# A change to a kernel

A Trainium2 kernel in Tile. Each change is traced through the code before it is run; then its result is given, and at the end why.

## The inputs

From the reference program:

~~~python
D_MODEL = 2048
BATCH = 1
SEQ = 1024
DEPTH = 1
DEC_BATCH = 8
DEC_SEQ = 1
PAST_LEN = 512
PAGE_SIZE = 128
BRANCH = D_MODEL // 4
MIX = 4 * BRANCH
H_DIFF = 4
DQK = BRANCH // (2 * H_DIFF)
DV = 2 * DQK
Q_BLOCK = 128
R_HEAD = 64
H_RWKV = BRANCH // R_HEAD
W_LORA = 64
A_LORA = 64
V_LORA = 32
N_SHIFT = 3 * BRANCH + W_LORA + A_LORA
DECAY_SCALE = 0.6065306597
LNX_EPS = 64e-5
M_HEADDIM = 64
H_MAMBA = BRANCH // M_HEADDIM
M_GROUPS = 2
M_STATE = 128
M_CONV = 4
CONV_CH = BRANCH + 2 * M_GROUPS * M_STATE
SSD_CHUNK = 128
H_X = 4
D_X = BRANCH // H_X
N_MEM = 256
RMS_EPS = 1e-5
IN_SIZES = (BRANCH, BRANCH, BRANCH, BRANCH, N_SHIFT, BRANCH, BRANCH, CONV_CH, H_MAMBA, BRANCH, BRANCH)
N_IN = 8 * BRANCH + N_SHIFT + CONV_CH + H_MAMBA
kernel_name = 'hymba_diff_rwkv7_mamba2_memory_step'
_first_inputs = setup_inputs
_narrow_inputs = setup_inputs
~~~

The reference program's inputs, by name, type and shape:

~~~text
x_prompt: float32 [1, 1024, 2048]
x_sample: float32 [8, 1, 2048]
cache_diff_k: float32 [1, 40, 128, 4, 2, 64]
cache_diff_v: float32 [1, 40, 128, 4, 128]
cache_mem_k: float32 [1, 8, 256, 4, 128]
cache_mem_v: float32 [1, 8, 256, 4, 128]
state_rwkv_shift: float32 [1, 8, 1664]
state_rwkv: float32 [1, 8, 8, 64, 64]
state_conv: float32 [1, 8, 3, 1024]
state_ssm: float32 [1, 8, 8, 64, 128]
page_table: int32 [8, 4]
mem_prompt: float32 [1, 256, 2048]
norm_g: float32 [1, 2048]
w_in: float32 [1, 2048, 6792]
w_out: float32 [1, 2048, 2048]
lam_q1: float32 [1, 64]
lam_k1: float32 [1, 64]
lam_q2: float32 [1, 64]
lam_k2: float32 [1, 64]
subln_g: float32 [1, 128]
shift_mu: float32 [1, 1664]
w0: float32 [1, 512]
w_up: float32 [1, 64, 512]
a0: float32 [1, 512]
a_up: float32 [1, 64, 512]
k_k: float32 [1, 512]
k_a: float32 [1, 512]
r_k: float32 [1, 8, 64]
lnx_g: float32 [1, 512]
lnx_b: float32 [1, 512]
vres_0: float32 [0, 512]
vres_a: float32 [0, 512, 32]
vres_b: float32 [0, 32, 512]
conv_w: float32 [1, 4, 1024]
conv_b: float32 [1, 1024]
dt_bias: float32 [1, 8]
a_log: float32 [1, 8]
d_skip: float32 [1, 8]
gnorm_g: float32 [1, 512]
mem_norm_g: float32 [1, 2048]
w_mk: float32 [1, 2048, 512]
w_mv: float32 [1, 2048, 512]
final_g: float32 [2048]
~~~

## The kernel

This version passes the check below. Parts that the changes do not touch are left out, as marked.

~~~python
import math
from contextlib import ExitStack, contextmanager
import numpy as np
import concourse.bass as bass
import concourse.tile as tile
import concourse.bacc as bacc
from concourse import mybir
from concourse.bass_utils import run_bass_kernel_spmd
F32 = mybir.dt.float32
F32R = mybir.dt.float32r
I32 = mybir.dt.int32
AF = mybir.ActivationFunctionType
# ... lines 13 to 19 left out
G = 344
NG = 3
KT = 16
KP = 4
RMS_EPS = 1e-5
# ... lines 25 to 28 left out
OFF = dict(dq=0, dk=512, dv=1024, dg=1536, rs=2048, rg=3712, mz=4224, mxbc=4736, mdt=5760, xq=5768, xg=6280)
# ... lines 30 to 37 left out
def constants():
# ... lines 39 to 47 left out
    for n in (1, 2, 4, 8, 16):
# ... lines 49 to 51 left out
        mt = (a // (2 * n) == b // (2 * n)) & (b % (2 * n) >= n) & (a % (2 * n) < n)
# ... lines 53 to 58 left out
    c["le"] = (p[:, None] <= p[None, :])
    c["gt"] = (p[:, None] > p[None, :])
    c["ones"] = np.ones((128, 128))
# ... lines 62 to 68 stand in the diff
            o += c[k].shape[1]
        tables.append(np.ascontiguousarray(np.concatenate([np.asarray(c[k], np.float32) for k in names], 1)))
    return tables, off
RWKV_CONST = ("gmask", "m1", "eye64", "mt", "bones", "ind2", "reset")
CST, COFF = constants()
# ... lines 74 to 91 left out
class Stream:
# ... lines 93 to 95 left out
    def __call__(self):
        saved = self.tc.cur_priority
        self.tc.cur_priority = self.p
# ... lines 99 to 104 stand in the diff
        nc = self.nc
        pool = lambda n, b, **k: ctx.enter_context(tc.tile_pool(name=n, bufs=b, **k))
        self.hi = Stream(tc, 1_000)
        tc.cur_priority = 4_000_000
        self.now = 0.0
        self.events = {}
        self.dram = pool("dram", 1, space=DRAM)
        self.cp = pool("cp", 1)
        self.hp = pool("hp", 1)
        self.wp = pool("wp", 2)
        self.ev = pool("ev", 5)
        self.pj = pool("pj", 1, space=PSUM)
        self.pb = pool("pb", 3, space=PSUM)
# ... lines 118 to 131 left out
        self.svB = d("svB", [6, 32, 128])
        self.syB = d("syB", [64, 64])
# ... lines 134 to 139 stand in the diff
        self.ssA = d("ssA", [32, 2])
        self.svX = d("svX", [32, 128])
    def ps(self, name="mx", ring=None):
        ring = self.ring if ring is None else ring
        return (self.p2 if ring else self.pb).tile([128, 512], F32, name=name, tag="mx")
    def mm(self, out, lhsT, rhs, start, stop):
        cols = 1
        for n in out.shape[1:]:
            cols *= n
        f = 1.0 if lhsT.shape[0] > 64 else 0.5 if out.shape[0] > 64 else 0.4
        self.now += max(0.03, cols * f * 4 / 2400)
        self.nc.tensor.matmul(out, lhsT=lhsT, rhs=rhs, start=start, stop=stop)
    def tp(self, out, in_, ident):
        self.now += max(0.03, in_.shape[0] * 4 / 2400 / 2)
        self.nc.tensor.transpose(out, in_, ident)
    def mark(self, name):
        self.events[name] = self.now
    def have(self, name, delay=0.0):
        return name in self.events and self.now >= self.events[name] + delay
    def wait(self, name, delay=0.0):
        while not self.have(name, delay):
            yield None
    def rsqrt(self, pool, x, out, n, P=128, tag="nw"):
# ... lines 163 to 171 left out
    def powm(self, out, x, n, P=128):
        self.nc.gpsimd.tensor_tensor(out, x, self.mhalf[:P, :n], op=ALU.pow)
# ... lines 174 to 177 left out
        r = PROW[name] + j
        return self.pt[:, r:r + n]
# ... lines 180 to 204 stand in the diff
        self.cwh = d[:, 4:44]
        nc.vector.tensor_scalar(self.cwh, self.parn("conv_w", 0, 40), 0.5, None, op0=ALU.mult)
# ... lines 207 to 232 left out
        mm = cp.tile([128, 3, 8], F32, name="mm")
        nc.vector.tensor_copy(out=mm.rearrange("p a b -> p (a b)"), in_=lq[:, 256:280])
        nc.scalar.activation(mm[:, 0, :], mm[:, 0, :], AF.Exp)
        nc.vector.tensor_scalar(mm[:, 0, :], mm[:, 0, :], -1.0, None, op0=ALU.mult)
# ... lines 237 to 250 stand in the diff
        n = min(128, g * G + G - a)
# ... lines 252 to 286 stand in the diff
        hh = self.hp.tile([128, G], F32R, name=f"hh_{kt}_{g}", tag=f"hh{kt}_{g}")
        hl = self.hp.tile([128, G], F32R, name=f"hl_{kt}_{g}", tag=f"hl{kt}_{g}")
        if gain is None:
            nc.scalar.copy(hh, src)
            nc.vector.tensor_tensor(hl, src, hh.bitcast(F32), op=ALU.subtract)
        else:
            nc.scalar.activation(hh, src, AF.Copy, scale=gain)
            nc.vector.scalar_tensor_tensor(hl, src, gain, hh.bitcast(F32), op0=ALU.mult, op1=ALU.subtract)
# ... lines 295 to 330 stand in the diff
                    nc.tensor.matmul(a, lhsT=mh[:, q], rhs=wh, start=st, stop=False)
# ... lines 332 to 362 stand in the diff
    def load_piece(self, i):
        src, c0, m, kp = self.plan[i]
        if self.large and i % len(KO_OUT) == 0:
            raw = self.large()
            self.nc.sync.dma_start(out=raw, in_=src[:, c0:c0 + m].rearrange("(k p) c -> p k c", p=128))
            for n, k in enumerate(KO_OUT):
# ... lines 369 to 375 stand in the diff
    def split_piece(self, i):
        if i >= len(self.plan):
            return
        nc, m = self.nc, self.plan[i][2]
        raw = self.raw.pop(i)
        hi = self.wp.tile([128, KP, 128], F32R, name="whi", tag="whi")
        if m == 8:
            nc.vector.memset(raw[:, :, 8:32], 0.0)
            nc.scalar.copy(hi[:, :, :32], raw[:, :, :32])
            nc.vector.tensor_tensor(hi[:, :, 32:40], raw[:, :, :8], hi[:, :, :8].bitcast(F32), op=ALU.subtract)
            self.split[i] = hi, None
            return
        lo = self.wp.tile([128, KP, 128], F32R, name="wlo", tag="wlo")
        nc.scalar.copy(hi, raw)
        nc.vector.tensor_tensor(lo, raw, hi.bitcast(F32), op=ALU.subtract)
        self.split[i] = hi, lo
# ... lines 392 to 399 left out
    def block(self, src, c0, groups, evac, ko):
        nc = self.nc
        acc = {g: self.pj.tile([128, 512], F32, name=f"acc{g}", tag=f"pj{(g + self.turn) % 3}") for g in groups}
        for kp in ko:
            hi, lo = self.piece(src, c0, kp)
            for g in groups:
                for k in range(KP):
                    kt = kp * KP + k
                    a, b = self.hh[kt, g], self.hl[kt, g]
                    for x, y in ((hi, a), (hi, b), (lo, a)):
                        nc.tensor.matmul(acc[g][:, :G], lhsT=x[:, k, :], rhs=y,
                                         start=kp == ko[0] and k == 0 and x is hi and y is a,
                                         stop=kp == ko[-1] and k == KP - 1 and x is lo)
                        self.now += G / 2400
                        yield True
                if kp == ko[-1]:
                    evac(self, g, acc[g][:, :G])
    def block_dt(self):
        nc, c0 = self.nc, OFF["mdt"]
        acc = {g: self.pj.tile([128, 512], F32, name=f"acc{g}", tag=f"pj{(g + self.turn) % 3}") for g in range(NG)}
        for kp in KO_IN:
            hi = self.piece(self.I["w_in"], c0, kp)[0]
            for g in range(NG):
                for k in range(KP):
                    kt = kp * KP + k
# ... lines 425 to 429 left out
        for g in range(NG):
            e = self.ev.tile([128, G + 3], F32, name="evd", tag="ev")[:8, :G]
            f = self.ev.tile([128, G + 3], F32, name="evd", tag="ev")[:8, :G]
            nc.scalar.copy(e, acc[g][:8, :G])
# ... lines 434 to 440 stand in the diff
    def step_acc(self):
        if self.acc is None:
            return False
        try:
            return bool(next(self.acc))
# ... lines 446 to 452 stand in the diff
        while self.lanes or K.spawn or (all_acc and self.acc is not None):
            moved = False
            for g in K.spawn:
                self.lanes.append([g, K.now])
            K.spawn.clear()
            for lane in self.lanes:
                if lane[1] <= K.now:
                    try:
                        r = next(lane[0])
                    except StopIteration:
                        self.lanes.remove(lane)
                        moved = True
                        break
                    if r is not None:
# ... lines 467 to 473 stand in the diff
            assert idle < 10000, "no lane can go on"
            later = [lane[1] for lane in self.lanes if lane[1] > K.now]
            K.now = min(later + [K.now + 0.5])
class EvPlain:
    def __init__(self, dst, scale=1.0):
        self.dst, self.scale = dst, scale
# ... lines 480 to 498 left out
        nc.scalar.activation(e, p, AF.Copy, scale=K.omu[:, j:j + 1])
# ... lines 500 to 544 left out
        nc.scalar.activation(t, p, AF.Tanh, scale=0.5)
# ... lines 546 to 556 left out
        nc.scalar.activation(t, p, AF.Tanh, scale=0.5)
# ... lines 558 to 560 left out
def bc(ap, n):
    return ap.unsqueeze(len(ap.shape)).to_broadcast(list(ap.shape) + [n])
# ... lines 563 to 565 left out
    ps = lambda name: K.ps(name, 1)
# ... lines 567 to 579 left out
    sq = P.tile([128, nb, n], F32, name="ksq", tag=f"ksq{n}")
# ... lines 581 to 592 left out
        pb = ps("p_kb")
# ... lines 594 to 618 left out
class Rwkv:
    NB, UNITS = 2, 16
# ... lines 621 to 628 stand in the diff
        self.u = {}
    TWO = ("nl", "tm", "rn", "gst4", "bon128")
    def tile(self, shape, dt, name, tag, bufs=None):
        return self.pool.tile(shape, dt, name=name, tag=tag, bufs=2 if tag in self.TWO else 1)
    def lanes(self):
        return [self.products(), self.elements(), self.norm()]
    def elements(self):
        K, nc, P, nb = self.K, self.K.nc, self, self.NB
        N, J = nb * 128, nb * 2
        yield from K.wait(f"rs{RS_A[-1]}", 6.0)
        for it in range(self.UNITS):
            b0, t0 = it // 8 * nb, it % 8 * 128
            if it == 8:
                yield from K.wait(f"rs{RS_B[-1]}", 6.0)
# ... lines 643 to 645 left out
            if it:
                yield from K.wait(f"b_v{it - 1}")
# ... lines 648 to 660 left out
            if it:
                yield from K.wait(f"b_s{it - 1}")
# ... lines 663 to 677 left out
    def products(self):
        K, nc, P, nb, S = self.K, self.K.nc, self, self.NB, self.S
        N, J = nb * 128, nb * 2
        ps = lambda name: K.ps(name, 0)
        m1 = K.c("m1").unsqueeze(1).to_broadcast([128, J, 64])
        gm = K.c("gmask").unsqueeze(1).to_broadcast([128, J, 128])
        e64 = K.c("eye64").unsqueeze(1)
        mt = K.c("mt").rearrange("p (l t) -> p l t", l=4)
        for it in range(self.UNITS):
            b0 = it // 8 * nb
            yield from K.wait(f"b_e{it}", 3.0)
            ar, bk, pe, v, bon = self.u.pop(it)
            gs = P.tile([128, 2, J, 128], F32, name="gs", tag="gs")
            at = P.tile([128, J, 64], F32, name="at", tag="at")
# ... lines 692 to 768 left out
            if it:
                yield from K.wait(f"b_n{it - 1}")
# ... lines 771 to 825 left out
    def norm(self):
        K, nc, P, nb = self.K, self.K.nc, self, self.NB
        for it in range(self.UNITS):
            yield from K.wait(f"b_s{it}", 1.0)
# ... lines 830 to 846 left out
    st = P.tile([128, 3, nh], F32, name="gst", tag=f"gst{nh}")[:rows]
# ... lines 848 to 850 left out
    sq = P.tile([128, nh, 64], F32, name="gsq", tag=f"gsq{nh}")[:rows]
# ... lines 852 to 872 left out
        def tile(self, shape, dt, name, tag, bufs=None):
            return P.tile(shape, dt, name=name, tag=tag)
# ... lines 875 to 895 left out
    rows = P.tile([128, 2, 128], F32, name="srow", tag="srow")
# ... lines 897 to 931 left out
        nc.vector.tensor_tensor(t, bc(sa, 64), vb(5), op=ALU.mult)
# ... lines 933 to 962 left out
def mamba_dt(K, PD, P):
# ... lines 964 to 980 left out
    nc.scalar.activation(u, u, AF.Exp, scale=-1.0)
# ... lines 982 to 991 left out
    nc.vector.tensor_scalar(u, u, 2.0, None, op0=ALU.mult)
# ... lines 993 to 1025 stand in the diff
            K.mm(p[:, g * 128:g * 128 + 128], lhsT=xb[:, g, :], rhs=xb[:, 2 + g, :], start=True, stop=True)
        gm = P.tile([128, 2, 128], F32, name="gm", tag="gm")
        nc.vector.tensor_tensor(gm, p[:, :256].rearrange("p (g t) -> p g t", g=2),
                                K.c("le").unsqueeze(1).to_broadcast([128, 2, 128]), op=ALU.mult)
        r84 = r8.rearrange("p (g h) t -> p g h t", g=2)
        nc.vector.tensor_tensor(r84, r84, gm.unsqueeze(2).to_broadcast([128, 2, 4, 128]), op=ALU.mult)
# ... lines 1032 to 1038 left out
        xt = P.tile([128, 8, 64], F32, name="xdt", tag="xdt")
        nc.vector.tensor_tensor(xt, pv, bc(d1, 64), op=ALU.mult)
        y = P.tile([128, 8, 64], F32, name="my", tag="my")
        nc.vector.tensor_tensor(y, pv, bc(K.dsk, 64), op=ALU.mult)
# ... lines 1043 to 1049 left out
        nc.scalar.copy(flat(bt), p[:, :256])
        yield 1.5
        p = K.ps("p_yd", 1)
# ... lines 1053 to 1058 stand in the diff
            K.mm(p[:, g * 256:g * 256 + 256], lhsT=xb[:, 2 + g, :], rhs=flat(St[:, 4 * g:4 * g + 4, :]),
                             start=True, stop=True)
# ... lines 1061 to 1069 left out
        nc.vector.tensor_tensor(flat(St), flat(St), p, op=ALU.add)
# ... lines 1071 to 1074 left out
        nc.vector.tensor_tensor(flat(y), flat(y), p, op=ALU.mult)
        sq = P.tile([128, 512], F32, name="mysq", tag="xdt")
        ss = P.tile([128, 2], F32, name="myss", tag="myss", bufs=2)
        nc.scalar.activation(sq, flat(y), AF.Square, accum_out=ss[:, 0:1])
# ... lines 1079 to 1108 left out
    xs = P.tile([128, 8, 8], F32, name="smx", tag="smx")
# ... lines 1110 to 1115 left out
    rows = P.tile([64, 128], F32, name="smr", tag="smr")
# ... lines 1117 to 1125 left out
    sc = P.tile([128, 4], F32, name="ssc", tag="ssc")
# ... lines 1127 to 1141 left out
    ss = []
    for k in range(4):
        ss.append(P.tile([128, 8, 128], F32, name="sms", tag="sms", bufs=4))
# ... lines 1145 to 1171 left out
    sq = P.tile([128, 4, 8], F32, name="smq", tag="smq")
# ... lines 1173 to 1183 left out
def mixer_a(K, P):
    nc = K.nc
    for h in range(4):
        yield from K.wait(f"dq{h}", 6.0)
# ... lines 1188 to 1192 left out
        for t, src in ((k2, K.sA[4 + h]), (q2, K.sA[h])):
# ... lines 1194 to 1215 left out
        ss = P.tile([128, 3, 8], F32, name="ass", tag="ass")
        def scores(i):
# ... lines 1218 to 1237 left out
            for c in range(2):
                nc.scalar.activation(e[:, c, :nk], e[:, c, :nk], AF.Exp, bias=m[:, c, 0:1], accum_out=z[:, c:c + 1])
            nc.vector.reciprocal(z, z)
# ... lines 1241 to 1247 stand in the diff
                p = K.ps("p_kv", 1)
# ... lines 1249 to 1302 left out
    nc, I, O = K.nc, K.I, K.O
# ... lines 1304 to 1310 left out
    rows = P.tile([96, 128], F32, name="sar", tag="sar")
    nc.scalar.copy(rows, p[:96, :128])
    nc.sync.dma_start(out=K.svA, in_=rows)
    for i, on in ((32, "k_sample"), (64, "v_sample")):
# ... lines 1315 to 1326 left out
    nc.vector.tensor_scalar(pt[:, 1, :], pt[:, 0, :], 128.0, K.c("pidx"), op0=ALU.mult, op1=ALU.add)
# ... lines 1328 to 1330 left out
    sc = P.tile([128, 4, 64], F32, name="sasc", tag="sasc")
    ahead = []
# ... lines 1333 to 1357 left out
    nc.scalar.activation(e, e, AF.Exp, bias=m[:, 1:2], accum_out=m[:, 2:3])
    nc.vector.reciprocal(m[:, 3:4], m[:, 2:3])
    nc.vector.tensor_scalar(e, e, m[:, 3:4], None, op0=ALU.mult)
    cb = P.tile([64, 32], F32, name="sacb", tag="sacb")
# ... lines 1362 to 1370 left out
    ahead = []
# ... lines 1372 to 1393 left out
    sq = P.tile([128, 32], F32, name="saq", tag="saq")
# ... lines 1395 to 1401 left out
    nc.vector.scalar_tensor_tensor(o, o, K.sub8, rr, op0=ALU.mult, op1=ALU.mult)
# ... lines 1403 to 1440 left out
            o = P.tile([128, 256], F32, name="xo", tag="xo", bufs=2)
# ... lines 1442 to 1444 left out
    nc, I = K.nc, K.I
# ... lines 1446 to 1452 left out
    rows = P.tile([32, 128], F32, name="sxr", tag="sxr")
    nc.scalar.copy(rows, p[:32, :128])
    nc.sync.dma_start(out=K.svX, in_=rows)
    sc = P.tile([128, 2, 32], F32, name="sxsc", tag="sxsc")
    ahead = []
# ... lines 1458 to 1490 left out
    ahead = []
# ... lines 1492 to 1511 left out
class EvOut:
    def __init__(self, cb, xo, ss, done, fg=None, late=0.0):
        self.cb, self.xo, self.ss, self.done, self.fg, self.late = cb, xo, ss, done, fg, late
    def __call__(self, K, g, p):
        e = K.ev.tile([128, G + 3], F32, name="evy", tag="ev")[:, :G]
        K.nc.scalar.copy(e, p)
        K.spawn.append(self.rows(K, g, e))
    def rows(self, K, g, e):
        nc, cb = K.nc, self.cb
        yield 2.0 + self.late
        q = K.ps("p_out", g % 2)
        for k in range(3):
            n = self.xo(g, k, cb)[1]
            K.tp(q[:n, k * 128:k * 128 + 128], e[:, k * 128:k * 128 + n], K.id)
        for k in range(3):
            xt, n = self.xo(g, k, cb)
            nc.vector.tensor_tensor(xt, xt, q[:n, k * 128:k * 128 + 128], op=ALU.add)
            nc.scalar.activation(q[:n, k * 128:k * 128 + 128], xt, AF.Square, accum_out=self.ss[:n, 3 * g + k, cb:cb + 1])
            if self.fg is not None:
                nc.vector.tensor_tensor(xt, xt, self.fg(cb)[:n], op=ALU.mult)
        self.done[g] += 1
# ... lines 1533 to 1539 left out
def output(K, D):
    nc, I = K.nc, K.I
    PC = 256
    with K.tc.tile_pool(name="op", bufs=1) as P:
        ss = P.tile([128, 9, 16], F32, name="oss", tag="oss")
        sr = P.tile([128, 9, 2], F32, name="osr", tag="osr")
        done = [0] * NG
        kts = [kp * KP + k for kp in KO_OUT for k in range(KP)]
        rows = {(g, k): K.x_rows(g, k) for g in range(NG) for k in range(3)}
        xo = {}
# ... lines 1550 to 1553 left out
                    xo[g, k] = P.tile([128, 2048], F32, name=f"xo_{g}_{k}", tag="xo", bufs=6)
# ... lines 1555 to 1558 left out
        D.run([residual()], all_acc=True)
# ... lines 1560 to 1585 left out
        fg, fin = [], []
        def finish():
            yield 8.0
            for g in range(2):
                while done[g] < 16:
# ... lines 1591 to 1607 stand in the diff
            for j in range(2048 // PC):
                t = K.hp.tile([128, G], F32, name=f"fg_{j}", tag=f"hh{kts[j]}_0")[:, :PC]
                nc.sync.dma_start(out=t, in_=I["final_g"][:, j * PC:j * PC + PC].to_broadcast([128, PC]))
                fg.append(t)
                for k in range(3):
                    src, n = rows[2, k]
                    t = K.hp.tile([128, G], F32, name=f"xo_2_{k}", tag=slots.pop(0))[:, :PC]
                    for p0, r, ap in src:
                        nc.sync.dma_start(out=t[p0:p0 + r], in_=ap[:, j * PC:j * PC + PC])
                    xo[2, k].append(t)
# ... lines 1618 to 1624 stand in the diff
                yield from K.block(I["w_out"], cb * 128, [2], EvOut(cb, tokens, ss, done, gain, 4.0 if cb < 2 else 0.0),
                                   KO_OUT)
                K.turn += 1
        D.acc = blocks()
        D.run([last_group()], all_acc=True)
# ... lines 1630 to 1642 left out
RS_A, RS_B = (12, 0, 1, 4, 5, 8, 9), (2, 3, 6, 7, 10, 11)
ORDER = ([(n, j) for j in range(4) for n in ("dk", "dv", "dq")] + [("rs", j) for j in RS_A] + [("xq", j) for j in range(4)] +
         [("rs", j) for j in RS_B] + [("mdt", 0)] + [("mxbc", j) for j in range(8)] + [("mz", j) for j in range(4)] +
         [(n, j) for n in ("rg", "xg", "dg") for j in range(4)])
KO_IN = [0, 1, 2, 3]
KO_OUT = [1, 2, 3, 0]
def projections(K):
    W = K.I["w_in"]
    allg = list(range(NG))
    gates = {"rg": (4, "b"), "dg": (0, "a"), "xg": (12, "x")}
    evac = dict(dk=lambda j: EvPlain(K.sA[4 + j]), dv=lambda j: EvPlain(K.sA[8 + j]), dq=lambda j: EvPlain(K.sA[j], 0.125),
                mxbc=EvConv, mz=lambda j: EvSilu(K.sg[j]), xq=lambda j: EvPlain(K.sX[j], 128 ** -0.5), rs=EvShift)
    def ready(*names):
# ... lines 1656 to 1664 stand in the diff
        if name == "mdt":
            yield from K.block_dt()
        else:
            if name in gates:
                o, m = gates[name]
                yield from ready(m, "s" + m)
# ... lines 1671 to 1677 stand in the diff
    yield from K.wait("xq3", 6.0)
    with pool("xap") as P:
        a, b = mixer_x(K, P, (0, 1)), mixer_x(K, P, (2, 3))
        for _ in range(200):
            for g in (a, b):
                r = next(g, "end")
                if r != "end":
                    yield r / 2
    K.mark("x")
    with pool("sxp") as P:
        yield from samples_x(K, P)
    K.mark("sx")
    yield from K.wait(f"rs{RS_B[-1]}", 2.0)
    with pool("so") as P:
        yield from shift_out(K, P)
    yield 20.0
    with pool("sbp") as P:
        yield from samples_b(K, P)
    K.mark("sb")
def lane_dt(K, P, P2):
    K.dt = yield from mamba_dt(K, P, P2)
def lane_m(K):
    yield from K.wait("mz3", 6.0)
    with K.tc.tile_pool(name="mmp", bufs=1, side="right") as P:
        yield from mixer_m(K, P, K.dt)
def lane_s(K):
    with K.tc.tile_pool(name="sap", bufs=1) as P:
        yield from samples_a(K, P)
    K.mark("sa")
    with K.tc.tile_pool(name="mmr", bufs=1) as P:
        yield from samples_m(K, P, K.dt)
def step(ctx, tc, I, O):
    K = Kern(ctx, tc, I, O)
    pool = lambda n: tc.tile_pool(name=n, bufs=1)
# ... lines 1712 to 1728 stand in the diff
        ("mem_k", (256, 512), (1, 1, 256, 4, 128)), ("mem_v", (256, 512), (1, 1, 256, 4, 128)),
# ... lines 1730 to 1734 left out
def layout(inputs):
# ... lines 1736 to 1754 left out
    r["small"] = np.concatenate([a[n].reshape(1, -1) for n in (
# ... lines 1756 to 1762 stand in the diff
    arrays = layout(inputs)
    nc = bacc.Bacc("TRN2", target_bir_lowering=False, num_devices=1)
    I = {k: nc.dram_tensor("in_" + k, v.shape, mybir.dt.from_np(v.dtype), kind="ExternalInput").ap()
         for k, v in arrays.items()}
    O = {n: nc.dram_tensor("out_" + n, s, F32, kind="ExternalOutput").ap() for n, s, _ in OUTS}
# ... lines 1768 to 1772 left out
~~~

## The check

Each version is built for the chip and then run in the instruction-level simulator with its race detector on. The run must end, and the outputs must be finite and agree with the reference within bounds. A version can fail by a data race, a semaphore race, a deadlock, NaN or inf, wrong values, a read of memory that it has not written, or a refusal by the build. The simulator fills memory that was never written with NaN and refuses most reads of bytes that still belong to an earlier tile. Tile gives a tile its slot at its first write; tiles of one tag take their slots in the order in which the code first writes them, while other ready work may be reordered; a deadlock over slots is found when the kernel is built.

## Change 1, to the kernel above

~~~diff
--- before.py
+++ after.py
@@ -62,7 +62,7 @@
     c["pidx"] = p[:, None]
     c["reset"] = np.tile((t % 64 != 0), (128, 4))
     tables, off = [], {}
-    for t, names in enumerate((("ident", "le", "gt", "ones", "pidx"), RWKV_CONST)):
+    for t, names in enumerate((("ident",), ("le", "gt", "ones", "pidx"), RWKV_CONST)):
         o = 0
         for k in names:
             off[k] = (t, o, c[k].shape[1])
@@ -99,6 +99,12 @@
         yield
         self.p = self.tc.cur_priority
         self.tc.cur_priority = saved
+COLS = 4
+XBUFS, WARM = 10, 20
+FINCB, AHEAD = 3, 4
+XL = [1] * 12 + [2] * 4
+X_WAIT = 8.0, 6.0, 3.0
+FIRST, FIRST_G = 2, [0]
 class Kern:
     def __init__(self, ctx, tc, I, O):
         self.ctx, self.tc, self.nc, self.I, self.O = ctx, tc, tc.nc, I, O
@@ -134,6 +140,7 @@
         self.syB2 = d("syB2", [64, 64])
         self.svM = d("svM", [64, 128])
         self.sdM = d("sdM", [3, 8, 8])
+        self.sda = d("sda", [64, 128])
         self.srM = d("srM", [8, 2, 4, 2, 128])
         self.syM = d("syM", [64, 64])
         self.svA = d("svA", [96, 128])
@@ -180,25 +187,28 @@
     def c(self, name):
         t, o, n = COFF[name]
         return self.cst[t][:, o:o + n]
-    def setup(self, su):
+    def setup_columns(self, su):
         nc, I, cp = self.nc, self.I, self.cp
-        self.cst = [cp.tile([128, CST[0].shape[1]], F32, name="cst"), None]
+        self.cst = [cp.tile([128, CST[i].shape[1]], F32, name=f"cst{i}") for i in range(2)] + [None]
         nc.scalar.dma_start(out=self.cst[0], in_=I["cst0"])
         self.id = self.c("ident")
-        pr = su.tile([128, 128], F32, name="pr")
+        pr = su.tile([128, 128], F32, name="pr", tag="pr")
         nc.gpsimd.memset(pr, 0.0)
         nc.scalar.dma_start(out=pr[:NPROW, :], in_=I["params"])
-        lq = su.tile([128, 280], F32, name="lq")
-        nc.scalar.dma_start(out=lq, in_=I["small"].to_broadcast([128, 280]))
-        st = su.tile([128, 128], F32, name="st")
-        nc.scalar.dma_start(out=st[:104, :], in_=I["state_rwkv_shift"].rearrange("b (j c) -> (b j) c", c=128))
-        sc = su.tile([128, 2, 128], F32, name="sc")
-        nc.scalar.dma_start(out=sc[:96], in_=I["state_conv"].rearrange("(h b) t (j c) -> (b t j) h c", h=2, c=128))
-        nc.scalar.dma_start(out=self.O["conv_sample"][:, 0:2, :], in_=I["state_conv"][:, 1:3, :])
         self.pt = cp.tile([128, 128], F32, name="pt")
         p = self.ps("p_pt", 1)
         nc.tensor.transpose(p[:, :128], pr, self.id)
         nc.vector.tensor_copy(out=self.pt, in_=p[:, :128])
+    def setup(self, su):
+        nc, I, cp = self.nc, self.I, self.cp
+        nc.gpsimd.dma_start(out=self.cst[1], in_=I["cst1"])
+        lq = su.tile([128, 280], F32, name="lq", tag="lq")
+        nc.gpsimd.dma_start(out=lq, in_=I["small"].to_broadcast([128, 280]))
+        st = su.tile([128, 128], F32, name="st", tag="pr")
+        nc.gpsimd.dma_start(out=st[:104, :], in_=I["state_rwkv_shift"].rearrange("b (j c) -> (b j) c", c=128))
+        sc = su.tile([128, 280], F32, name="sc", tag="lq")[:, :256].rearrange("p (h c) -> p h c", h=2)
+        nc.gpsimd.dma_start(out=sc[:96], in_=I["state_conv"].rearrange("(h b) t (j c) -> (b t j) h c", h=2, c=128))
+        nc.gpsimd.dma_start(out=self.O["conv_sample"][:, 0:2, :], in_=I["state_conv"][:, 1:3, :])
         d = cp.tile([128, 66], F32, name="der")
         self.kah = d[:, 0:4]
         nc.vector.tensor_scalar(self.kah, self.parn("k_a", 0, 4), 0.5, None, op0=ALU.mult)
@@ -237,14 +247,16 @@
         self.negA, self.dtb, self.dsk = mm[:, 0, :], mm[:, 1, :], mm[:, 2, :]
         self.rawB = cp.tile([128, 13, 9], F32, name="rawB")
         self.rawM = cp.tile([128, 8, 11], F32, name="rawM")
-    def rms_rows(self, pool, xt, rows, tag):
+    def rms_rows(self, pool, halves, rows, tag):
         nc = self.nc
-        sq = pool.tile([128, 2048], mybir.dt.bfloat16, name="sq", tag=tag + "sq", bufs=1)
-        ss = pool.tile([128, 2], F32, name="ss", tag=tag + "ss", bufs=2)
-        nc.scalar.activation(sq[:rows], xt[:rows], AF.Square, accum_out=ss[:rows, 0:1])
-        nc.vector.tensor_scalar(ss[:rows, 0:1], ss[:rows, 0:1], 1.0 / 2048, RMS_EPS, op0=ALU.mult, op1=ALU.add)
-        self.powm(ss[:rows, 1:2], ss[:rows, 0:1], 1, rows)
-        return ss[:rows, 1:2]
+        ss = pool.tile([128, 3], F32, name="ss", tag=tag + "ss", bufs=2)[:rows]
+        for i, x in enumerate(halves):
+            sq = pool.tile([128, 1024], mybir.dt.bfloat16, name="sq", tag="sq", bufs=1)
+            nc.scalar.activation(sq[:rows], x[:rows], AF.Square, accum_out=ss[:, i:i + 1])
+        nc.vector.tensor_tensor(ss[:, 0:1], ss[:, 0:1], ss[:, 1:2], op=ALU.add)
+        nc.vector.tensor_scalar(ss[:, 0:1], ss[:, 0:1], 1.0 / 2048, RMS_EPS, op0=ALU.mult, op1=ALU.add)
+        self.powm(ss[:, 2:3], ss[:, 0:1], 1, rows)
+        return ss[:, 2:3]
     def x_rows(self, g, k):
         xp, xs = self.I["x_prompt"], self.I["x_sample"]
         a = g * G + k * 128
@@ -252,35 +264,56 @@
         if a + n > T:
             return [(0, T - a, xp[a:T, :]), (T - a, NB_S, xs)], n
         return [(0, n, xp[a:a + n, :])], n
+    def warm_up(self, pool, n):
+        nc = self.nc
+        z = pool.tile([128, 560], mybir.dt.bfloat16, name="zero", tag="lq")[:, :G]
+        nc.vector.memset(z, 0.0)
+        nc.scalar.activation(z[:, 0:1], z[:, 0:1], AF.Square)
+        p = self.ps("p_zero", 1)
+        for i in range(n):
+            nc.tensor.matmul(p[:, :G], lhsT=z[:, :128], rhs=z, start=i == 0, stop=i == n - 1)
+    def half(self, xp, name):
+        return xp.tile([128, 1024], F32, name=name, tag="xt", bufs=XBUFS)
+    def load_x(self, xp, g, k, a, after=None):
+        nc = self.nc
+        src, n = self.x_rows(g, k)
+        x = self.x[g, k, a] = self.half(xp, f"xt_{g}_{k}_{a}")
+        if after is not None:
+            nc.vector.tensor_copy(out=x[:, 0:1], in_=after[:, 0:1])
+        for p0, rows, ap in src:
+            nc.gpsimd.dma_start(out=x[p0:p0 + rows, :], in_=ap[:, a * 1024:a * 1024 + 1024])
     def load_h(self, xp):
         nc = self.nc
         self.hh, self.hl = {}, {}
-        self.mhalf = self.cp.tile([128, 16], F32, name="mhalf")
-        nc.gpsimd.memset(self.mhalf, -0.5)
         for g in range(NG):
-            with self.hi():
-                xts = []
-                for k in range(3):
-                    xt = xp.tile([128, 2048], F32, name=f"xt_{g}_{k}", tag="xt", bufs=5)
-                    src, n = self.x_rows(g, k)
-                    for p0, r, ap in src:
-                        nc.sync.dma_start(out=xt[p0:p0 + r, :], in_=ap)
+            xts = []
+            for k in range(3):
+                for a in range(2):
+                    while (g, k, a) not in self.x:
+                        if self.have("macc") or g == 2:
+                            with self.hi():
+                                self.load_x(xp, g, k, a)
+                        else:
+                            yield None
+                with self.hi():
+                    xt, n = [self.x[g, k, a] for a in range(2)], self.x_rows(g, k)[1]
                     rs = self.rms_rows(xp, xt, n, "x")
-                    nc.vector.tensor_scalar(xt[:n], xt[:n], rs, None, op0=ALU.mult)
+                    for x in xt:
+                        nc.vector.tensor_scalar(x[:n], x[:n], rs, None, op0=ALU.mult)
                     xts.append((xt, n))
-                if g == 0:
-                    self.setup(xp)
-                    self.load_pieces(2)
-            yield 17.0 if g == 0 else 6.0
+            if g == 2:
+                yield from self.wait("macc")
+            yield X_WAIT[g]
             for kt in range(KT):
                 with self.hi():
                     p = self.ps("p_h", kt % 2)
                     for k, (xt, n) in enumerate(xts):
-                        self.tp(p[:, k * 128:k * 128 + n], xt[:n, kt * 128:kt * 128 + 128], self.id[:n, :n])
+                        c = kt % 8 * 128
+                        self.tp(p[:, k * 128:k * 128 + n], xt[kt // 8][:n, c:c + 128], self.id[:n, :n])
                     self.split_act(kt, g, p[:, :G], self.par("norm_g", kt))
-                    if g == 0 and kt == 8:
-                        self.split_piece(0)
                 yield 0.5
+            if g == 0:
+                self.setup(xp)
             self.mark(f"h{g}")
     def split_act(self, kt, g, src, gain):
         nc = self.nc
@@ -295,36 +328,71 @@
         self.hh[kt, g], self.hl[kt, g] = hh, hl
     def memory(self, mp):
         nc, I, O = self.nc, self.I, self.O
-        mts = []
-        for k in range(2):
-            mt = mp.tile([128, 2048], F32, name=f"mem_{k}", tag="mem")
-            nc.sync.dma_start(out=mt, in_=I["mem_prompt"][k * 128:k * 128 + 128, :])
-            rs = self.rms_rows(mp, mt, 128, "m")
-            nc.vector.tensor_scalar(mt, mt, rs, None, op0=ALU.mult)
-            mts.append(mt)
-        acc = [self.ps(f"macc{j}", j == 3) for j in range(4)]
-        yield 8.0
-        for kt in range(KT):
-            p = self.ps("p_m", 1)
+        self.mhalf = self.cp.tile([128, 16], F32, name="mhalf")
+        nc.gpsimd.memset(self.mhalf, -0.5)
+        ws, self.x = {}, {}
+        xs = [(g, k, a) for g in range(3) for k in range(3) for a in range(2)][:XBUFS + 6]
+        def weights(kt):
+            for j, wn in enumerate(("w_mk", "w_mv")):
+                w = (mp if kt % 2 else self.wp).tile([128, 512], F32, name=f"wm_{kt}_{j}", tag="raw", bufs=2)
+                nc.sync.dma_start(out=w, in_=I[wn][kt * 128:kt * 128 + 128, :])
+                ws[kt, j] = w
+        def split(kt):
+            r = []
+            for j in range(2):
+                w = ws.pop((kt, j))
+                wh = self.wp.tile([128, 512], F32R, name=f"wmh_{kt}_{j}", tag="whi")
+                wl = self.wp.tile([128, 512], F32R, name=f"wml_{kt}_{j}", tag="wlo")
+                nc.scalar.copy(wh, w)
+                nc.vector.tensor_tensor(wl, w, wh.bitcast(F32), op=ALU.subtract)
+                r.append((wh, wl))
+            return r
+        with self.hi():
+            self.warm_up(mp, WARM)
+            mts = [[None, None], [None, None]]
+            for a in range(2):
+                for k in range(2):
+                    mts[k][a] = self.half(mp, f"mem_{k}_{a}")
+                    nc.sync.dma_start(out=mts[k][a], in_=I["mem_prompt"][k * 128:k * 128 + 128, a * 1024:a * 1024 + 1024])
+                    if a == k == 0:
+                        self.setup_columns(mp)
+                weights(a)
+        acc = [self.pj.tile([128, 512], F32, name=f"macc{j}", tag=f"pj{j}") for j in range(3)] + [self.ps("macc3", 0)]
+        mhl = {}
+        def columns(kt):
+            p = self.ps("p_m", kt % 2)
+            c = kt % 8 * 128
             for k in range(2):
-                self.tp(p[:, k * 128:k * 128 + 128], mts[k][:, kt * 128:kt * 128 + 128], self.id)
-            mh = mp.tile([128, 256], F32R, name=f"mh_{kt}", tag="mh")
-            ml = mp.tile([128, 256], F32R, name=f"ml_{kt}", tag="ml")
+                self.tp(p[:, k * 128:k * 128 + 128], mts[k][kt // 8][:, c:c + 128], self.id)
+            mh = self.hp.tile([128, G], F32R, name=f"mh_{kt}", tag=f"hh{kt}_2")[:, :256]
+            ml = self.hp.tile([128, G], F32R, name=f"ml_{kt}", tag=f"hl{kt}_2")[:, :256]
             gain = self.par("mem_norm_g", kt)
             nc.scalar.activation(mh, p[:, :256], AF.Copy, scale=gain)
             nc.vector.scalar_tensor_tensor(ml, p[:, :256], gain, mh.bitcast(F32), op0=ALU.mult, op1=ALU.subtract)
-            ws = []
-            for j, wn in enumerate(("w_mk", "w_mv")):
-                with self.hi():
-                    w = mp.tile([128, 512], F32, name=f"wm_{kt}_{j}", tag="wm")
-                    wh = mp.tile([128, 512], F32R, name=f"wmh_{kt}_{j}", tag="wmh")
-                    wl = mp.tile([128, 512], F32R, name=f"wml_{kt}_{j}", tag="wml")
-                    nc.sync.dma_start(out=w, in_=I[wn][kt * 128:kt * 128 + 128, :])
-                    nc.scalar.copy(wh, w)
-                    nc.vector.tensor_tensor(wl, w, wh.bitcast(F32), op=ALU.subtract)
-                ws.append((wh, wl))
-            yield 1.2
-            for j, (wh, wl) in enumerate(ws):
+            mhl[kt] = mh, ml
+        yield 6.0
+        with self.hi():
+            weights(2)
+            weights(3)
+        rs = []
+        with self.hi():
+            w = split(0)
+            columns(0)
+        for kt in range(KT):
+            with self.hi():
+                nw = split(kt + 1) if kt < KT - 1 else None
+                for i in range(COLS * kt + 1, min(KT, COLS * kt + COLS + 1)):
+                    columns(i)
+                for _ in range(XL[kt]):
+                    if xs and (xs[0][0] < 2 or self.have("h0")):
+                        self.load_x(mp, *xs.pop(0), after=w[1][1].bitcast(F32))
+                if kt + 4 < KT:
+                    weights(kt + 4)
+                if (kt + 1) * COLS >= KT and not rs:
+                    rs = [self.rms_rows(mp, mts[k], 128, f"m{k}") for k in range(2)]
+                    self.mark("mem rows")
+            mh, ml = mhl.pop(kt)
+            for j, (wh, wl) in enumerate(w):
                 for k in range(2):
                     q = slice(k * 128, k * 128 + 128)
                     a, st, sp = acc[2 * j + k], kt == 0, kt == KT - 1
@@ -332,31 +400,37 @@
                     nc.tensor.matmul(a, lhsT=ml[:, q], rhs=wh, start=False, stop=False)
                     nc.tensor.matmul(a, lhsT=mh[:, q], rhs=wl, start=False, stop=sp)
                     self.now += 0.64
-            yield 0.0
+                    yield 0.0
+            w = nw
         for j, on in enumerate(("mem_k", "mem_v")):
             for k in range(2):
-                e = mp.tile([128, 512], F32, name=f"me_{j}_{k}", tag="wm")
-                nc.scalar.copy(e, acc[2 * j + k])
+                e = mp.tile([128, 512], F32, name=f"me_{j}_{k}", tag="me", bufs=2)
+                nc.scalar.activation(e, acc[2 * j + k], AF.Copy, scale=rs[k])
+                if j == k == 1:
+                    self.mark("macc")
                 nc.sync.dma_start(out=O[on][k * 128:k * 128 + 128, :], in_=e)
                 if j == 0:
                     yield 1.0
                     p = self.ps("p_mk", 1)
                     for h in range(4):
                         self.tp(p[:, h * 128:h * 128 + 128], e[:, h * 128:h * 128 + 128], self.id)
-                    f = mp.tile([128, 512], F32, name=f"mf_{k}", tag="wm")
+                    f = mp.tile([128, 512], F32, name=f"mf_{k}", tag="me", bufs=2)
                     nc.vector.tensor_copy(out=f, in_=p)
                     nc.sync.dma_start(out=self.smk[:, :, k * 128:k * 128 + 128].rearrange("h d m -> d h m"),
                                       in_=f.rearrange("d (h m) -> d h m", h=4))
+        with self.hi():
+            self.load_pieces(2)
+            self.split_piece(0)
         self.mark("mem")
     def plan_weights(self):
         p, w = [], self.I["w_in"]
-        for name, j in ORDER[:3] + ORDER:
+        for name, j in ORDER[:FIRST] + ORDER:
             p += [(w, OFF[name] + j * 128, 8 if name == "mdt" else 128, kp) for kp in KO_IN]
         for i in range(2):
             for cb in range(16):
                 p += [(self.I["w_out"], cb * 128, 128, kp) for kp in KO_OUT]
         self.plan, self.at, self.loaded, self.raw, self.split = p, 0, 0, {}, {}
-        self.ahead, self.large = 2, None
+        self.ahead, self.large, self.more = 2, None, None
     def load_pieces(self, to):
         while self.loaded < min(to, len(self.plan)):
             self.load_piece(self.loaded)
@@ -369,7 +443,8 @@
                 self.raw[i + n] = raw[:, k * KP:(k + 1) * KP, :]
             self.loaded += len(KO_OUT)
             return
-        raw = self.raw[i] = self.wp.tile([128, KP, 128], F32, name="raw", tag="raw")
+        pool = self.more if self.more and i % 2 else self.wp
+        raw = self.raw[i] = pool.tile([128, KP, 128], F32, name="raw", tag="raw", bufs=2)
         self.loaded += 1
         self.nc.sync.dma_start(out=raw[:, :, :m], in_=src[kp * KP * 128:(kp + 1) * KP * 128, c0:c0 + m].rearrange(
             "(k p) c -> p k c", p=128))
@@ -434,7 +509,6 @@
             nc.scalar.copy(f, acc[g][32:40, :G])
             nc.vector.tensor_tensor(e, e, f, op=ALU.add)
             nc.sync.dma_start(out=self.sdt[:, g * G:g * G + G], in_=e)
-BATCH = 8
 class Driver:
     def __init__(self, K, acc):
         self.K, self.acc, self.lanes = K, acc, []
@@ -446,7 +520,7 @@
         except StopIteration:
             self.acc = None
             return False
-    def run(self, gens, all_acc=False):
+    def run(self, gens, all_acc=False, batch=8):
         K = self.K
         self.lanes = [[g, K.now] for g in gens]
         idle = 0
@@ -467,7 +541,7 @@
                         lane[1] = K.now + r
                         moved = True
                         break
-            if moved or sum([self.step_acc() for _ in range(BATCH)]):
+            if moved or sum([self.step_acc() for _ in range(batch)]):
                 idle = 0
                 continue
             idle += 1
@@ -621,8 +695,8 @@
     def __init__(self, K, pool):
         self.K, self.pool = K, pool
         self.S = pool.tile([128, 4, 64], F32, name="S", tag="S")
-        K.cst[1] = pool.tile([128, CST[1].shape[1]], F32, name="cst1", tag="cst1")
-        K.nc.sync.dma_start(out=K.cst[1], in_=K.I["cst1"])
+        K.cst[2] = pool.tile([128, CST[2].shape[1]], F32, name="cst2", tag="cst2")
+        K.nc.sync.dma_start(out=K.cst[2], in_=K.I["cst2"])
         K.up = pool.tile([128, 512], F32, name="up", tag="up")
         K.nc.sync.dma_start(out=K.up, in_=K.I["up"])
         K.nc.gpsimd.memset(self.S, 0.0)
@@ -993,33 +1067,43 @@
     dt = PD.tile([128, 2, 9, 8], F32, name="dt", tag="mdt")
     nc.vector.scalar_tensor_tensor(dt[:, 0], z, 0.0, u, op0=ALU.max, op1=ALU.add)
     nc.vector.tensor_tensor(dt[:, 1], dt[:, 0], K.negA.unsqueeze(1).to_broadcast([128, 9, 8]), op=ALU.mult)
+    yield 8.0
+    p = K.ps("p_ex", 1)
+    for i, n in enumerate(("le", "gt", "ones")):
+        K.mm(p[:, i * 64:i * 64 + 64], lhsT=K.c(n), rhs=dt[:, 1, :8].rearrange("p k h -> p (k h)"), start=True, stop=True)
+    K.ex = PD.tile([128, 3, 8, 8], F32, name="mex", tag="mex")
+    nc.scalar.activation(K.ex.rearrange("p i k h -> p (i k h)"), p[:, :192], AF.Exp)
+    p = K.ps("p_dat", 1)
+    K.tp(p[:64, :128], dt[:, 1, :8].rearrange("p k h -> p (k h)"), K.id)
+    o = P.tile([64, 128], F32, name="dat", tag="gm")
+    nc.scalar.copy(o, p[:64, :128])
+    nc.sync.dma_start(out=K.sda, in_=o)
     return dt
 def mixer_m(K, P, dt):
     nc = K.nc
     St = P.tile([128, 8, 64], F32, name="St", tag="St")
     nc.gpsimd.memset(St, 0.0)
     flat = lambda x: x.rearrange("p a b -> p (a b)")
+    def decays(c):
+        r8 = P.tile([128, 8, 128], F32, name="r8", tag="r8")
+        nc.sync.dma_start(out=r8, in_=K.sda[c * 8:c * 8 + 8, :].unsqueeze(0).to_broadcast([128, 8, 128]))
+        return r8
+    nxt = decays(0)
+    lt = P.tile([128, 8, 128], F32, name="lt", tag="lt")
+    rep = lambda n: K.c(n).unsqueeze(1).to_broadcast([128, 8, 128])
+    nc.gpsimd.tensor_tensor(lt, rep("le"), rep("ident"), op=ALU.subtract)
     for c in range(8):
         t0 = c * 128
+        r8 = nxt
         x = P.tile([128, 4, 128], F32, name="mxx", tag="mxx")
         nc.sync.dma_start(out=x, in_=K.sM[0:4, :, t0:t0 + 128].rearrange("b p t -> p b t"))
         xb = P.tile([128, 4, 128], F32, name="mxb", tag="mxb")
         nc.sync.dma_start(out=xb, in_=K.sM[4:8, :, t0:t0 + 128].rearrange("b p t -> p b t"))
         da, d1 = dt[:, 1, c, :], dt[:, 0, c, :]
         yield 2.5
-        r8 = P.tile([128, 8, 128], F32, name="r8", tag="r8")
-        nc.vector.tensor_tensor(r8, K.c("le").unsqueeze(1).to_broadcast([128, 8, 128]), bc(da, 128), op=ALU.mult)
-        for a in range(2):
-            yield 1.5
-            p = K.ps("p_seg", 1)
-            K.mm(p, lhsT=K.c("gt"), rhs=flat(r8[:, 4 * a:4 * a + 4]), start=True, stop=True)
-            nc.scalar.activation(flat(r8[:, 4 * a:4 * a + 4]), p, AF.Exp)
-        yield 0.3
-        p = K.ps("p_ex", 1)
-        for i, n in enumerate(("le", "gt", "ones")):
-            K.mm(p[:, i * 8:i * 8 + 8], lhsT=K.c(n), rhs=da, start=True, stop=True)
-        ex = P.tile([128, 3, 8], F32, name="ex", tag="ex", bufs=2)
-        nc.scalar.activation(flat(ex), p[:, :24], AF.Exp)
+        nc.vector.tensor_tensor_scan(flat(r8), flat(r8), flat(lt), 0.0, op0=ALU.add, op1=ALU.mult)
+        nc.scalar.activation(flat(r8), flat(r8), AF.Exp)
+        ex = K.ex[:, :, c]
         yield 0.3
         p = K.ps("p_g", 1)
         for g in range(2):
@@ -1053,6 +1137,7 @@
         for h in range(8):
             K.mm(p[:, h * 64:h * 64 + 64], lhsT=r8[:, h, :], rhs=xt[:, h, :], start=True, stop=True)
         nc.vector.tensor_tensor(flat(y), flat(y), p, op=ALU.add)
+        nxt = decays(c + 1) if c < 7 else None
         yield 0.5
         p = K.ps("p_yo", 1)
         for g in range(2):
@@ -1241,7 +1326,7 @@
             nc.vector.tensor_tensor(z, z, K.lam, op=ALU.mult)
             nc.vector.tensor_scalar(e[:, 1, :nk], e[:, 1, :nk], z[:, 1:2], None, op0=ALU.mult)
             nc.vector.scalar_tensor_tensor(e[:, 0, :nk], e[:, 0, :nk], z[:, 0:1], e[:, 1, :nk], op0=ALU.mult, op1=ALU.add)
-            return e, K.now + 1.5 + nk * 0.009
+            return e, K.now + 1.5 + nk * 0.012
         nxt = scores(0)
         for src, dst, keep in ((kT, K.O["k_prompt"], None), (vT, K.O["v_prompt"], v)):
             for a in range(2):
@@ -1591,17 +1676,22 @@
                     yield None
                 for k in range(3):
                     r, n = rstd(g, k)
-                    for j, t in enumerate(fg):
-                        x = xo[g, k][:n, j * PC:j * PC + PC]
-                        nc.vector.scalar_tensor_tensor(x, x, r, t[:n], op0=ALU.mult, op1=ALU.mult)
+                    for j in range(4):
+                        x = xo[g, k][:n, j * 512:j * 512 + 512]
+                        if j % 2:
+                            nc.scalar.activation(x, x, AF.Copy, scale=r)
+                        else:
+                            nc.vector.tensor_scalar(x, x, r, None, op0=ALU.mult)
                     for p0, m, ap in out_rows(K, g, k)[0]:
                         nc.sync.dma_start(out=ap, in_=xo[g, k][p0:p0 + m, :])
-                    yield 2.5
+                    yield 5.0
             fin.append(True)
         def blocks():
-            K.ahead = 3
+            K.ahead, K.more = AHEAD, P
             for cb in range(16):
-                yield from K.block(I["w_out"], cb * 128, [0, 1], EvOut(cb, tokens, ss, done), KO_OUT)
+                fc = P.tile([128, 128], F32, name="fgc", tag="fgc", bufs=2)
+                nc.sync.dma_start(out=fc, in_=I["final_g"][:, cb * 128:cb * 128 + 128].to_broadcast([128, 128]))
+                yield from K.block(I["w_out"], cb * 128, [0, 1], EvOut(cb, tokens, ss, done, lambda cb, t=fc: t), KO_OUT)
             slots = [f"hh{j}_1" for j in kts] + [f"hl{j}_1" for j in kts]
             for k in range(3):
                 xo[2, k] = []
@@ -1618,7 +1708,7 @@
             K.spawn.append(finish())
             gain = lambda cb: fg[cb * 128 // PC][:, cb * 128 % PC:cb * 128 % PC + 128]
             for cb in range(16):
-                if cb == 3:
+                if cb == FINCB:
                     while not fin:
                         yield False
                     K.large, K.ahead = (lambda: P.tile([128, 16, 128], F32, name="oraw", tag="xo", bufs=6)), 8
@@ -1656,9 +1746,9 @@
         for n in names:
             while not K.have(n):
                 yield False
-    yield from ready("h0")
-    for name, j in ORDER[:3]:
-        yield from K.block(W, OFF[name] + j * 128, [0], evac[name](j), KO_IN)
+    yield from ready("macc", *(f"h{g}" for g in FIRST_G))
+    for name, j in ORDER[:FIRST]:
+        yield from K.block(W, OFF[name] + j * 128, FIRST_G, evac[name](j), KO_IN)
         K.turn += 1
     yield from ready("h1", "h2")
     for i, (name, j) in enumerate(ORDER):
@@ -1671,7 +1761,7 @@
                 ev = EvGate(o + j)
             else:
                 ev = evac[name](j)
-            yield from K.block(W, OFF[name] + j * 128, [1, 2] if i < 3 else allg, ev, KO_IN)
+            yield from K.block(W, OFF[name] + j * 128, [g for g in allg if i >= FIRST or g not in FIRST_G], ev, KO_IN)
         K.mark(f"{name}{j}")
 def lane_x(K):
     pool = lambda n: K.tc.tile_pool(name=n, bufs=1, side="right")
@@ -1712,17 +1802,17 @@
     K.plan_weights()
     D = Driver(K, projections(K))
     with pool("xp") as P:
-        D.run([K.load_h(P)])
-    with tc.tile_pool(name="mp", bufs=2) as P:
-        D.run([K.memory(P)])
+        mem = K.memory(P)
+        next(mem)
+        D.run([K.load_h(P), mem], batch=8)
     with pool("ap") as P:
-        D.run([mixer_a(K, P)])
+        D.run([mixer_a(K, P)], batch=8)
     with pool("bp") as P:
-        D.run(Rwkv(K, P).lanes() + [lane_x(K)])
+        D.run(Rwkv(K, P).lanes() + [lane_x(K)], batch=8)
     with pool("mdt") as P:
         with pool("mdp") as P2:
             D.run([lane_dt(K, P, P2)])
-        D.run([lane_m(K), lane_s(K)])
+        D.run([lane_m(K), lane_s(K)], batch=8)
     output(K, D)
 OUTS = [("y_prompt", (T, 2048), (1, T, 2048)), ("y_sample", (8, 2048), (8, 1, 2048)),
         ("k_prompt", (T, 512), (1, 1, T, 4, 2, 64)), ("v_prompt", (T, 512), (1, 1, T, 4, 128)),
@@ -1756,7 +1846,7 @@
         "lam_q1", "lam_k1", "lam_q2", "lam_k2", "a_log", "dt_bias", "d_skip")], 1)
     r["d_skip"] = a["d_skip"].reshape(1, 8)
     r["final_g"] = a["final_g"].reshape(1, 2048)
-    r["cst0"], r["cst1"] = CST
+    r["cst0"], r["cst1"], r["cst2"] = CST
     r["alibi"], r["alibi_s"] = alibi_tables()
     return {k: np.ascontiguousarray(v) for k, v in r.items()}
 def kernel(**inputs):
~~~

### Trace

1. Hunks in order.
- constants: three tables (cst0 ident; cst1 le, gt, ones, pidx; cst2 RWKV). Scheduling constants added.
- New DRAM scratch `sda` [64,128].
- setup split into `setup_columns` and `setup`; tag "pr" shared by pr and st, tag "lq" shared by z, lq and sc; DMAs move to gpsimd.
- `rms_rows` works on two halves; tag "sq".
- `warm_up` (PSUM p_zero), `half` (tag "xt", 10 slots), `load_x`; `load_h` rewritten.
- `memory`: runs beside load_h, uses tags raw, whi, wlo, hh/hl{kt}_2, pj0..2, "me"; rstd is applied at evacuation.
- plan with FIRST=2, `more` pool, `batch` argument.
- Rwkv loads cst2.
- mamba_dt computes `K.ex` and writes `sda`; mixer_m replaces the segment matmuls by a scan.
- timing constant in mixer_a; finish/blocks apply the gain earlier (tag "fgc").
- projections wait for "macc"; step and layout follow.

2. Tag "lq". Pool xp is made by `tc.tile_pool(name=n, bufs=1)` and none of the three tiles passes `bufs`, so the tag has one slot. Order: z (warm_up), `lq = su.tile([128, 280], F32, name="lq", tag="lq")`, `sc = su.tile([128, 280], F32, name="sc", tag="lq")`. z is last read by the 20 warm-up matmuls, which depend only on the memset, so lq gets the slot. The DMA into sc must wait until every reader of lq has finished. The printed reader is `nc.vector.tensor_copy(out=mm..., in_=lq[:, 256:280])` on VectorE, which needs only the lq DMA.

3. Does a reader of lq stand behind something needing sc? The sc DMA waits on the gpsimd queue. Columns 0:256 of lq hold the lam vectors; their readers, and the readers of sc and st, lie in lines 207 to 232, which are left out. Tile may place other ready work ahead of an instruction waiting for a slot, so code order alone makes no cycle; a dependence of an lq reader on sc, by data or through slots, would be needed, and none is printed. The same holds for st after pr: pr's last reader is the transpose in `setup_columns`, long finished. No printed line makes a cycle here.

4. Constants written before use? `self.id` comes from cst0, loaded in `setup_columns` inside `next(mem)`, before `columns(0)`. `mhalf` is set at the top of `memory`. cst1 is loaded in `setup`, during load_h after g=0; its readers (le, gt, ones, pidx) come in later phases. `self.pt` serves `par("mem_norm_g")` and is written in `setup_columns`. `omu`, `cwh` are needed first by the rs and mxbc blocks, after "h1","h2".

5. Tag "xt", 10 slots. Writes: four mem halves, then x tiles. xs holds the first 16 of 18 entries. XL gives one load per kt for kt 0..11: kt 0..5 take g=0 (slots 5..10), kt 6..11 take g=1. The eleventh tile (1,0,0) needs a release. Mem tiles are read by `columns` (all 16 issued by kt=3: 1..4, 5..8, 9..12, 13..15) and by `rms_rows` at kt=3, where (3+1)*4>=16. So four slots free after kt=3, covering tiles 11..14, kt 6..9. Tiles 15 and 16 at kt 10, 11, (1,2,0) and (1,2,1), need g=0 tiles released, which needs load_h's transposes for g=0.

6. Is that a cycle? `load_x` first writes `x[:, 0:1]` with a VectorE copy from `w[1][1]`, the wl tile of this kt. That copy reads a "wlo" tile of wp (2 slots), so the tile is not released until the copy runs. With j=0,1 per kt, `split(kt+1)` needs both slots of kt released. So memory's progress past kt=10 waits for the g=0 x tiles. Those are released by 16 groups of transposes, `self.ps("p_h", kt % 2)`, and `split_act` into hh{kt}_0, fresh tags. Ring 0 is pb (3 slots), with macc3 holding one; ring 1 is p2. Two pb slots remain, and each p_h tile is released after split_act. The transposes need nothing from memory's later steps, so the chain ends.

7. g=2 loads inside memory happen only `self.have("h0")`. Tiles 17.. (g=2) need all of g=0 (6 slots, 2 already used by step 5, 4 left: exactly the four g=2 entries in xs). load_h loads the last two itself; they wait for g=1 tiles, released by g=1 transposes. If load_h reaches g=2 first it loads a tile while the entry is still in xs, and memory could load it again; the duplicate is a new tile with the same data, never corrupting one, though it costs a slot released at once after its writes.

8. hh{kt}_2 is shared by mh and the real hh for g=2. `yield from self.wait("macc")` puts the g=2 writes after the memory matmuls in code order. pj0..2 are reused by projections only after `ready("macc", ...)`. `acc` tiles are created before first write; order of first writes is kept.

9. "raw" in wp: weights(0) takes two wp slots, weights(2) waits for split(0), weights(kt+4) for split(kt+2). The sync queue holds these waits, with only weight loads behind them. [128,512] equals [128,4,128] in bytes. Closed.

10. Mem normalisation. acc rows are tokens (`lhsT=mh[:, q]`), so scaling by rs[k] per partition at evacuation is exact algebra. rs tiles use tags m0ss, m1ss, distinct. x uses "xss", read at once.

11. load_x partial write: the copy writes column 0 on all 128 partitions, the DMA overwrites it in the rows it loads; Tile orders the two writes. For g=2,k=2, n=88 and only `[:n]` is read.

12. Scan. r8[s,h,t]=da[t,h] broadcast from sda row k*8+h, matching the transpose of "p (k h)". lt = le − ident is 1 where t>s. State = (da[t] + state) * lt[s,t]: zero for t<=s, and at t=0 of every head lt=0 resets it. So it is the sum of da over s<t'<=t, the same as the old gt·(le·da). For t<s the value is exp(0)=1, masked by gm. da is negative, so no overflow. Both SBUF inputs start at partition 0. The operand order (data0 op0 state) op1 data1 is assumed; the Trainium skill does not say it, so this remains a risk. Under the other common form, (da + state) and then times lt, the result is the same reading.

13. r8 has one slot; `decays(c + 1)` follows the last r8 reader (p_yd matmuls). `K.ex[:, :, c]` is [128,3,8] as before; p[:, :192] holds three 64-column groups each with start=True and no accumulation. Tag "gm" in mdp is a separate pool. The gpsimd subtract reads SBUF only.

14. Output. For g=0,1 the gain is now multiplied in EvOut.rows after the Square, finish applies only r: correct. fgc has 2 slots; rows run 2 time units after evacuation, within the next block, before fc of cb+2 is written. `K.more = P` gives 4 raw slots for ahead=4; P's "raw" adds 4 KiB and fgc 1 KiB, a total that cannot be formed from the printed lines.

15. Space in xp: xt 40 KiB, sq 2, raw 4, me 4, small tags about 2: near 52 KiB against about 48 before; `ap` is not simultaneous. Growth is modest.

16. Plan: ORDER[:2] for g=0, then i<2 run [1,2]; consistent with plan_weights. `load_pieces(2)` and `split_piece(0)` come after "macc" is marked, with yields only for j==0, before the mark; so they precede the first block.

17. Weighing. No certain fault appears in the printed lines. Possible ones: a slot deadlock through the single "lq" slot or the wlo/xt chain, and space in the output phase. The riskiest new access is the copy from `w[1][1]` in load_x, closed because g=0 transposes depend on nothing later in memory. A pass is forecast.

Verdict before the run: it passes the check (chance of passing: 62 in 100).

### Result

The version passed the check.

## Why change 1 passed

A near version deadlocked:

~~~text
DeadlockException: Deadlock detected!
Tile xt_0_2_1_186 (needed by I-187, InstDMACopy from kernel.py::285) is waiting for a slot of tag 'xt' of pool 'xp' (bufs=9); all of that tag's slots are held by mem_0_0_103, mem_0_1_121, mem_1_0_115, mem_1_1_123, xt_0_0_0_156, xt_0_0_1_158, xt_0_1_0_170, xt_0_1_1_172, xt_0_2_0_184.
Tile p_h_770 (needed by I-771, InstMatmult from kernel.py::158) is waiting for a slot of tag 'mx' of pool 'pb' (bufs=3); all of that tag's slots are held by macc3_155, p_h_705, p_h_732.
[cut]
~~~

From that version to this one (the hunks that bear on the fault; 14 others are left out):

~~~diff
--- before.py
+++ after.py
@@ -100,7 +100,10 @@
         self.p = self.tc.cur_priority
         self.tc.cur_priority = saved
-XBUFS, WMBUFS, WARM = 9, 3, 20
+COLS = 4
+XBUFS, WARM = 10, 20
+FINCB, AHEAD = 3, 4
+XL = [1] * 12 + [2] * 4
 X_WAIT = 8.0, 6.0, 3.0
-FIRST, FIRST_G = 1, [0, 1]
+FIRST, FIRST_G = 2, [0]
 class Kern:
     def __init__(self, ctx, tc, I, O):
@@ -271,18 +275,27 @@
     def half(self, xp, name):
         return xp.tile([128, 1024], F32, name=name, tag="xt", bufs=XBUFS)
+    def load_x(self, xp, g, k, a, after=None):
+        nc = self.nc
+        src, n = self.x_rows(g, k)
+        x = self.x[g, k, a] = self.half(xp, f"xt_{g}_{k}_{a}")
+        if after is not None:
+            nc.vector.tensor_copy(out=x[:, 0:1], in_=after[:, 0:1])
+        for p0, rows, ap in src:
+            nc.gpsimd.dma_start(out=x[p0:p0 + rows, :], in_=ap[:, a * 1024:a * 1024 + 1024])
     def load_h(self, xp):
         nc = self.nc
         self.hh, self.hl = {}, {}
         for g in range(NG):
-            with self.hi():
-                xts = []
-                for k in range(3):
-                    src, n = self.x_rows(g, k)
-                    xt = []
-                    for a in range(2):
-                        x = self.half(xp, f"xt_{g}_{k}_{a}")
-                        for p0, rows, ap in src:
-                            nc.gpsimd.dma_start(out=x[p0:p0 + rows, :], in_=ap[:, a * 1024:a * 1024 + 1024])
-                        xt.append(x)
+            xts = []
+            for k in range(3):
+                for a in range(2):
+                    while (g, k, a) not in self.x:
+                        if self.have("macc") or g == 2:
+                            with self.hi():
+                                self.load_x(xp, g, k, a)
+                        else:
+                            yield None
+                with self.hi():
+                    xt, n = [self.x[g, k, a] for a in range(2)], self.x_rows(g, k)[1]
                     rs = self.rms_rows(xp, xt, n, "x")
                     for x in xt:
@@ -365,10 +382,14 @@
             with self.hi():
                 nw = split(kt + 1) if kt < KT - 1 else None
-                for i in range(2 * kt + 1, min(KT, 2 * kt + 3)):
+                for i in range(COLS * kt + 1, min(KT, COLS * kt + COLS + 1)):
                     columns(i)
-                if kt + 2 < KT:
-                    weights(kt + 2)
-                if kt == 7:
+                for _ in range(XL[kt]):
+                    if xs and (xs[0][0] < 2 or self.have("h0")):
+                        self.load_x(mp, *xs.pop(0), after=w[1][1].bitcast(F32))
+                if kt + 4 < KT:
+                    weights(kt + 4)
+                if (kt + 1) * COLS >= KT and not rs:
                     rs = [self.rms_rows(mp, mts[k], 128, f"m{k}") for k in range(2)]
+                    self.mark("mem rows")
             mh, ml = mhl.pop(kt)
             for j, (wh, wl) in enumerate(w):
~~~

The tightest place is tag "xt", shared by the four mem halves and the x halves. Each `p_h` tile collects transposes of all three k, and `rms_rows` needs both halves, so all six g=0 halves must be resident together. Four plus six is 10.

The near version had `XBUFS` 9. Its message shows four mem and five x tiles holding the slots, and xt_0_2_1_186 waiting. p_h_705 and p_h_732 cannot finish without that tile, and with macc3_155 they fill pool pb, so p_h_770 waits. The mem halves are freed only after `columns` and `rms_rows` at `kt == 7`. The even `p_m` tiles share tag "mx" of pb and likely stood behind p_h_770; the message is cut before it names them.

The rule is the checker's, borne out by the message: a slot is taken at first write, in code order within a tag, and held until the last access.

Two measures now protect the place. `XBUFS, WARM = 10, 20` lets g=0 load with no release. With `COLS = 4` every `p_m` is written by kt=3, while `while (g, k, a) not in self.x` holds load_h's first `p_h` until the load at kt=5. Either protection alone: not run. The pass settles nothing about the chip.

The trace in hindsight. Step 5 decided it: "kt 0..5 take g=0 (slots 5..10)"; its counts hold. Step 6 left out that `p_m` shares pb with `p_h`, the likely closing link of the near deadlock.

False: step 2, "depend only on the memset"; the matmuls also read column 0, written by the `AF.Square` activation. Step 9, "only weight loads behind them"; the mem_k, mem_v and `smk` stores follow on the sync queue. Step 1's "DMAs move to gpsimd" is too broad: `setup_columns` keeps the cst0 and params loads on `nc.scalar.dma_start`. Step 12's "other common form" is the assumed order written out again, so it took away none of the risk.

Step 3 rested on left-out lines; step 7's release of a duplicate and step 12's scan order were guesses. The pass settles, for the build and simulator, the "lq" slot, the scan values and the space doubts of steps 14 and 15.

To carry over. When two lanes are merged and share a pool tag, add up the tiles that must be resident together and compare the sum with `bufs`. Then check whether the work that frees one lane's tiles needs a PSUM tag that the other lane's partly written tiles can fill first.
